# A change to a kernel

A Trainium2 kernel in Tile. Each change is traced through the code before it is run; then its result is given, and at the end why.

## The inputs

From the reference program:

~~~python
D_MODEL = 1024
BATCH = 1
SEQ = 512
DEPTH = 1
N_META = 16
GRID_W = 64
Q_BLOCK = 128
EPS = 1e-6
A_HEADS = 8
A_HEAD_DIM = 64
A_QK_WIDTH = A_HEADS * 2 * A_HEAD_DIM
A_V_WIDTH = A_HEADS * 2 * A_HEAD_DIM
B_HEADS = 8
B_KV_HEADS = 2
B_GROUP = B_HEADS // B_KV_HEADS
B_HEAD_DIM = 128
B_Q_WIDTH = B_HEADS * B_HEAD_DIM
B_KV_WIDTH = B_KV_HEADS * B_HEAD_DIM
ROPE_THETA = 10000.0
SPLITS = (A_QK_WIDTH, A_QK_WIDTH, A_V_WIDTH, B_Q_WIDTH, B_KV_WIDTH, B_KV_WIDTH, D_MODEL, D_MODEL)
IN_WIDTH = sum(SPLITS)
N_EXPERTS = 16
EXPERT_FF = 512
CAPACITY_FACTOR = 2
kernel_name = 'hybrid_diffattn_axialgqa_ecmoe_encoder'
_drawn_inputs = setup_inputs
def setup_inputs(seed: int = 0) -> dict:
    key = jax.random.key(seed)
    ks = jax.random.split(key, 24)
    f32 = jnp.float32
    def nrm(k, shape, scale):
        return jax.random.normal(k, shape, f32) * scale
    def gain(k, shape):
        return 1.0 + 0.02 * jax.random.normal(k, shape, f32)
    return {
        'x': nrm(ks[0], (BATCH, SEQ, D_MODEL), 1.0),
        'meta_tokens': nrm(ks[1], (N_META, D_MODEL), 1.0),
        'g_mix': gain(ks[2], (DEPTH, D_MODEL)),
        'w_in': nrm(ks[3], (DEPTH, D_MODEL, IN_WIDTH), D_MODEL ** -0.5),
        'lambda_q1': nrm(ks[4], (DEPTH, A_HEAD_DIM), 0.1),
        'lambda_k1': nrm(ks[5], (DEPTH, A_HEAD_DIM), 0.1),
        'lambda_q2': nrm(ks[6], (DEPTH, A_HEAD_DIM), 0.1),
        'lambda_k2': nrm(ks[7], (DEPTH, A_HEAD_DIM), 0.1),
        'g_subln': gain(ks[8], (DEPTH, 2 * A_HEAD_DIM)),
        'g_qnorm': gain(ks[9], (DEPTH, B_HEAD_DIM)),
        'g_knorm': gain(ks[10], (DEPTH, B_HEAD_DIM)),
        'w_branch_a': nrm(ks[11], (DEPTH, A_V_WIDTH, D_MODEL), A_V_WIDTH ** -0.5),
        'w_branch_b': nrm(ks[12], (DEPTH, B_Q_WIDTH, D_MODEL), B_Q_WIDTH ** -0.5),
        'w_out': nrm(ks[13], (DEPTH, D_MODEL, D_MODEL), D_MODEL ** -0.5),
        'g_ffn': gain(ks[14], (DEPTH, D_MODEL)),
        'w_router': nrm(ks[15], (DEPTH, D_MODEL, N_EXPERTS), D_MODEL ** -0.5),
        'w_gate': nrm(ks[16], (DEPTH, N_EXPERTS, D_MODEL, EXPERT_FF), D_MODEL ** -0.5),
        'w_up': nrm(ks[17], (DEPTH, N_EXPERTS, D_MODEL, EXPERT_FF), D_MODEL ** -0.5),
        'w_down': nrm(ks[18], (DEPTH, N_EXPERTS, EXPERT_FF, D_MODEL), EXPERT_FF ** -0.5),
        'g_final': gain(ks[19], (D_MODEL,)),
    }
def setup_inputs(seed=0):
    import zlib
    import numpy as np
    out = dict(_drawn_inputs(seed))
    spreads = {}
    factors = {'g_mix': 3.076,
     'lambda_k1': 3.209,
     'lambda_q2': 3.39,
     'g_subln': 4.672,
     'g_qnorm': 8.0,
     'g_knorm': 8.0,
     'g_ffn': 4.249,
     'g_final': 2.842}
    for name, (base, spread) in spreads.items():
        noise = np.random.default_rng([zlib.crc32(name.encode()), seed]).standard_normal(out[name].shape)
        drawn = base * np.exp(spread * noise) if base else spread * noise
        out[name] = __import__('jax').numpy.asarray(drawn.astype(out[name].dtype))
    for name, factor in factors.items():
        out[name] = (out[name] * factor).astype(out[name].dtype)
    return out
~~~

## The kernel

This version passes the check below.

~~~python
import math
from contextlib import ExitStack
import numpy as np
import concourse.bass as bass
import concourse.tile as tile
from concourse import mybir
from concourse._compat import with_exitstack
F32 = mybir.dt.float32
F32R = mybir.dt.float32r
U32 = mybir.dt.uint32
I32 = mybir.dt.int32
AF = mybir.ActivationFunctionType
OP = mybir.AluOpType
AX = mybir.AxisListType
PSUM = bass.MemoryType.PSUM
DRAM = bass.MemoryType.DRAM
P = 128
D = 1024
S = 512
M = 16
L = S + M
HL = L // 2
NC = D // P
NH = 8
EPS = 1e-6
GRID_W = 64
THETA = 10000.0
NE = 16
FF = 512
CAP = 2 * L // NE
LAM_INIT = 0.8 - 0.6 * math.exp(-0.0)
QT = [(128 * i, 128) for i in range(4)] + [(S, M)]
C_QA, C_KA, C_VA, C_QB, C_KB, C_VB, C_GA, C_GB = 0, 1024, 2048, 3072, 4096, 4352, 4608, 5632
def MANUAL(tc):
    return tc.manual_schedule()
def shape_constants():
    pos = np.concatenate([np.arange(M, L), np.arange(M)])
    dist = np.abs(pos[:S, None] - pos[None, :]).astype(np.float32)
    dist[:, S:] = 0.0
    bias = -4.0 * dist
    n = np.arange(S)
    row = np.concatenate([n // GRID_W, np.zeros(M)]).astype(np.float32)
    col = np.concatenate([n % GRID_W, np.zeros(M)]).astype(np.float32)
    half = 64
    inv = np.float32(THETA) ** (-np.arange(0, half, 2, dtype=np.float32) / np.float32(half))
    inv = inv.astype(np.float32)
    ar = (row[None, :] * inv[:, None]).astype(np.float32)
    ac = (col[None, :] * inv[:, None]).astype(np.float32)
    cr, sr, cc, sc = np.cos(ar), np.sin(ar), np.cos(ac), np.sin(ac)
    cosT = np.concatenate([cr, cr, cc, cc]).astype(np.float32)
    sinT = np.concatenate([-sr, sr, -sc, sc]).astype(np.float32)
    ident = np.eye(P, dtype=np.float32)
    return {"c_bias": bias, "c_cos": cosT, "c_sin": sinT, "c_ident": ident}
@with_exitstack
def block_kernel(ctx: ExitStack, tc: tile.TileContext, x, meta_tokens, g_mix, w_in,
                 lambda_q1, lambda_k1, lambda_q2, lambda_k2, g_subln, g_qnorm, g_knorm,
                 w_branch_a, w_branch_b, w_out, g_ffn, w_router, w_gate, w_up, w_down,
                 g_final, c_bias, c_cos, c_sin, c_ident, out):
    nc = tc.nc
    w_in = w_in[0]
    wa, wb, wo = w_branch_a[0], w_branch_b[0], w_out[0]
    w_router, w_gate, w_up, w_down = w_router[0], w_gate[0], w_up[0], w_down[0]
    xr = x[0]
    ctx.enter_context(MANUAL(tc))
    def bcast(ap, n):
        return bass.AP(tensor=ap.tensor, offset=ap.offset, ap=[[0, P], [1, n]])
    def column(ap, n):
        return bass.AP(tensor=ap.tensor, offset=ap.offset, ap=[[1, n], [1, 1]])
    const = ctx.enter_context(tc.tile_pool(name="const", bufs=1))
    dram = ctx.enter_context(tc.tile_pool(name="dram", bufs=1, space=DRAM))
    keep = ctx.enter_context(tc.tile_pool(name="keep", bufs=1))
    wk = ctx.enter_context(tc.tile_pool(name="wk", bufs=1))
    psum = ctx.enter_context(tc.tile_pool(name="psum", bufs=1, space=PSUM))
    acc = dram.tile([L, D], F32, name="acc")
    urow = dram.tile([L, D], F32, name="urow")
    xT = dram.tile([NC, P, L], F32, name="xT")
    ident = const.tile([P, P], F32, name="ident")
    ones = const.tile([P, 2], F32R, name="ones")
    onef = const.tile([P, 2], F32, name="onef")
    gcol = const.tile([P, 3], F32, name="gcol")
    gsub, gq, gk = gcol[:, 0:1], gcol[:, 1:2], gcol[:, 2:3]
    zero = const.tile([P, 1], F32, name="zero")
    nlam = const.tile([P, 1], F32, name="nlam")
    idxu = const.tile([CAP, NE], U32, name="idxu")
    affc = const.tile([CAP, NE], F32, name="affc")
    rows = [const.tile([2, 5 * P], F32, name=f"rows{i}") for i in range(2)]
    def pz(w=HL):
        return psum.tile([P, 512], F32, tag="z", bufs=2, name="pz")
    def psc():
        return psum.tile([P, 2, 512], F32, tag="s", bufs=2, name="psc")
    def ptr():
        return psum.tile([P, 512], F32, tag="t", bufs=2, name="ptr")
    clk = [0.0]
    tasks = []
    class Task:
        def __init__(self, gen, delay=0.0, holds=()):
            self.gen, self.ready, self.holds = gen, clk[0] + delay, set(holds)
            tasks.append(self)
        def step(self):
            try:
                delay, freed = next(self.gen)
                self.ready = clk[0] + delay
                self.holds -= set(freed)
                return True
            except StopIteration:
                tasks.remove(self)
                return False
    def tick():
        for t in list(tasks):
            if t in tasks and t.ready <= clk[0]:
                t.step()
    def flush(name):
        while True:
            held = [t for t in tasks if name in t.holds]
            if not held:
                return
            held[0].step()
    def ftile(tag, name, bufs=1, dt=F32, m=P, own=None):
        while True:
            held = [t for t in tasks if tag in t.holds and own not in t.holds]
            if len(held) < bufs:
                break
            held[0].step()
        return wk.tile([m, L], dt, tag=tag, bufs=bufs, name=name)
    def mm(out, lhsT, rhs, start, stop, **kw):
        nc.tensor.matmul(out, lhsT=lhsT, rhs=rhs, start=start, stop=stop, **kw)
        n = 1
        for d in rhs.shape[1:]:
            n *= d
        clk[0] += max(107.0, n / 2.4 + 2.5)
    def tr(out, in_):
        m = in_.shape[0]
        nc.tensor.transpose(out, in_, ident[:m, :m])
        clk[0] += m / 1.2
    def halves(ap):
        return ap.rearrange("p (a b) -> p a b", a=2)
    def chunks(ap, c=4):
        return ap.rearrange("p (c q) -> p c q", c=c)
    def half(hf):
        return slice(hf * HL, (hf + 1) * HL)
    def hi_lo(hi, lo, src):
        nc.scalar.copy(hi, src)
        nc.vector.tensor_sub(lo, src, hi.bitcast(F32))
    def rsqrt(y, a, t):
        nc.vector.tensor_scalar(y.bitcast(I32), a.bitcast(I32), -0.5, 1597463007.0, op0=OP.mult, op1=OP.add)
        nc.vector.tensor_scalar(a, a, -0.5, None, op0=OP.mult)
        for _ in range(3):
            nc.vector.tensor_mul(t, y, y)
            nc.vector.tensor_mul(t, t, a)
            nc.vector.scalar_tensor_tensor(y, t, 1.5, y, op0=OP.add, op1=OP.mult)
    def rstd_col(ss, m, n):
        c = wk.tile([P, 3], F32, tag="rs", bufs=2, name="rs")
        a, y, t = c[:m, 0:1], c[:m, 1:2], c[:m, 2:3]
        nc.vector.tensor_scalar(a, ss, 1.0 / n, EPS, op0=OP.mult, op1=OP.add)
        rsqrt(y, a, t)
        return y
    def drain(gen):
        for _ in gen:
            pass
    nc.sync.dma_start(ident, c_ident)
    u_h = keep.tile([P, NC, L], F32R, tag="u_h", name="u_h")
    u_l = keep.tile([P, NC, L], F32R, tag="u_l", name="u_l")
    stream = []
    loaded, split = {}, {}
    def load_weights(j):
        if j < len(stream) and j not in loaded:
            w, c0 = stream[j]
            raw = wk.tile([P, NC, P], F32, tag="wraw", bufs=3, name="wraw")
            nc.sync.dma_start(raw, w[:, c0:c0 + P].rearrange("(c p) f -> p c f", p=P))
            loaded[j] = raw
    def split_weights(j):
        if j < len(stream) and j not in split:
            load_weights(j)
            wh = wk.tile([P, NC, P], F32R, tag="wh", bufs=2, name="wh")
            wl = wk.tile([P, NC, P], F32R, tag="wl", bufs=2, name="wl")
            hi_lo(wh, wl, loaded[j])
            split[j] = wh, wl
            load_weights(j + 3)
    def project(j, sh, sl, evac, step=4):
        split_weights(j)
        wh, wl = split.pop(j)
        split[j] = None
        for hf in range(2):
            cs = half(hf)
            ps = pz()
            seq = [(a[:, c, :], b[:, c, cs]) for c in range(NC) for a, b in ((wh, sh), (wh, sl), (wl, sh))]
            for i, (a, b) in enumerate(seq):
                mm(ps[:, :HL], a, b, i == 0, i == len(seq) - 1)
                if i % step == step - 1 and i + 1 < len(seq):
                    yield
                if hf == 0 and i == len(seq) // 2:
                    split_weights(j + 1)
            evac(hf, cs, ps[:, :HL])
            yield
    order = []
    for h in range(NH):
        order += [("qa", w_in, C_QA + h * P), ("ka", w_in, C_KA + h * P), ("va", w_in, C_VA + h * P)]
    order += [("kb", w_in, C_KB), ("vb", w_in, C_VB), ("kb", w_in, C_KB + P), ("qb", w_in, C_QB)]
    for h in range(NH):
        if h + 1 < NH:
            order.append(("qb", w_in, C_QB + (h + 1) * P))
        if h == 0:
            order.append(("vb", w_in, C_VB + P))
        order += [("ga", w_in, C_GA + h * P), ("ya", wa, h * P)]
    for d in range(NC):
        if d == 0:
            order += [("gb", w_in, C_GB), ("gb", w_in, C_GB + P)]
        elif d > 1:
            order.append(("gb", w_in, C_GB + d * P))
        order.append(("yb", wb, d * P))
    for d in range(NC):
        order.append(("wo", wo, d * P))
    stream += [(w, c) for _, w, c in order]
    jof = {}
    seen = {}
    for j, (n, _, _) in enumerate(order):
        jof[n, seen.get(n, 0)] = j
        seen[n] = seen.get(n, 0) + 1
    sub = ExitStack()
    first = sub.enter_context(tc.tile_pool(name="first", bufs=2))
    gm = first.tile([P, D], F32, name="gm", bufs=1)
    nc.gpsimd.dma_start(gm, bcast(g_mix, D))
    hts = []
    for i, (q0, m) in enumerate(QT):
        ht = first.tile([P, D], F32, tag="ht", bufs=5, name="ht")
        nc.sync.dma_start(ht[:m], xr[q0:q0 + m, :] if q0 < S else meta_tokens)
        hts.append(ht)
    for j in range(3):
        load_weights(j)
    for i, (q0, m) in enumerate(QT):
        ht = hts[i]
        junk = first.tile([P, D], F32, tag="junk", name="junk")
        ss = first.tile([P, 1], F32, tag="ss", name="ss")
        nc.scalar.activation(junk[:m], ht[:m], AF.Square, accum_out=ss[:m])
        y = rstd_col(ss[:m], m, D)
        hn = first.tile([P, D], F32, tag="hn", name="hn")
        nc.vector.scalar_tensor_tensor(hn[:m], ht[:m], y, gm[:m], op0=OP.mult, op1=OP.mult)
        xt = first.tile([P, NC, P], F32, tag="xt", name="xt")
        for b in range(2):
            pt = ptr()
            for c in range(4):
                nc.tensor.transpose(pt[:, c * m:(c + 1) * m],
                                    ht[:m, (4 * b + c) * P:(4 * b + c + 1) * P], ident[:m, :m])
            nc.scalar.copy(xt[:, 4 * b:4 * b + 4, :m], chunks(pt[:, :4 * m]))
        nc.gpsimd.dma_start(xT[:, :, q0:q0 + m].rearrange("c p q -> p c q"), xt[:, :, :m])
        for b in range(2):
            pt = ptr()
            for c in range(4):
                nc.tensor.transpose(pt[:, c * m:(c + 1) * m],
                                    hn[:m, (4 * b + c) * P:(4 * b + c + 1) * P], ident[:m, :m])
            hi_lo(u_h[:, 4 * b:4 * b + 4, q0:q0 + m], u_l[:, 4 * b:4 * b + 4, q0:q0 + m], chunks(pt[:, :4 * m]))
    nc.vector.memset(onef, 1.0 / P)
    nc.vector.tensor_copy(ones, onef)
    nc.vector.memset(zero, 0.0)
    for r in rows:
        nc.vector.memset(r, 1.0)
    nc.gpsimd.dma_start(gsub, column(g_subln, P))
    nc.gpsimd.dma_start(gq, column(g_qnorm, P))
    nc.gpsimd.dma_start(gk, column(g_knorm, P))
    nc.vector.tensor_scalar(gsub, gsub, 1.0 - LAM_INIT, None, op0=OP.mult)
    lamv = first.tile([P, 4, 64], F32, name="lamv")
    for i, lv in enumerate((lambda_q1, lambda_k1, lambda_q2, lambda_k2)):
        nc.gpsimd.dma_start(lamv[:, i, :], bcast(lv, 64))
    lamp = first.tile([P, 2, 64], F32, name="lamp")
    lams = const.tile([P, 2], F32, name="lams")
    for i in range(2):
        nc.vector.tensor_mul(lamp[:, i, :], lamv[:, 2 * i, :], lamv[:, 2 * i + 1, :])
    nc.vector.reduce_sum(lams, lamp, axis=AX.X)
    nc.scalar.activation(lams, lams, AF.Exp)
    nc.vector.tensor_sub(nlam, lams[:, 1:2], lams[:, 0:1])
    nc.vector.tensor_scalar(nlam, nlam, -LAM_INIT, None, op0=OP.add)
    sub.close()
    biases = keep.tile([P, 2, 4, L], F32, tag="m1", name="biases")
    kbuf = keep.tile([P, 2, 2, L], F32R, tag="obf", name="kbuf")
    nc.gpsimd.dma_start(biases[:, 0], c_bias.rearrange("(i p) k -> p i k", p=P))
    oah = keep.tile([P, NH, L], F32R, tag="o_h", name="oah")
    oal = keep.tile([P, NH, L], F32R, tag="o_l", name="oal")
    st_b = ExitStack()
    at = st_b.enter_context(tc.tile_pool(name="at", bufs=1))
    pb = st_b.enter_context(tc.tile_pool(name="pb", bufs=1))
    cosT = pb.tile([P, L], F32, name="cosT")
    sinT = pb.tile([P, L], F32, name="sinT")
    nc.gpsimd.dma_start(cosT, c_cos)
    nc.gpsimd.dma_start(sinT, c_sin)
    def split_pair(tag, bufs=2):
        h = at.tile([P, L], F32R, tag=tag + "h", bufs=bufs, name=tag + "h")
        l = at.tile([P, L], F32R, tag=tag + "l", bufs=bufs, name=tag + "l")
        return h, l
    def proj_split(j, h, l):
        yield from project(j, u_h, u_l, lambda hf, cs, ps: hi_lo(h[:, cs], l[:, cs], ps))
    def values(j, v, name):
        box = {}
        def evac(hf, cs, ps):
            if hf == 0:
                box["z"] = ftile("f0", "zv", 2)
            nc.scalar.copy(box["z"][:, cs], ps)
        yield from project(j, u_h, u_l, evac)
        z = box["z"]
        vh, vl = v
        def turn():
            pt = ptr()
            for c in range(4):
                tr(pt[:, c * P:(c + 1) * P], z[:, c * P:(c + 1) * P])
            hi_lo(vh[:, :4, :], vl[:, :4, :], chunks(pt))
            yield 0, ()
            pt = ptr()
            tr(pt[:M, :P], z[:, S:])
            hi_lo(vh[:M, 4, :], vl[:M, 4, :], pt[:M, :P])
        Task(turn(), 700, ["f0", name])
    def v_tiles():
        return (at.tile([P, 5, P], F32R, tag="vh", bufs=2, name="vh"),
                at.tile([P, 5, P], F32R, tag="vl", bufs=2, name="vl"))
    def wt_tiles():
        return (at.tile([P, 4, L], F32R, tag="wth", name="wth"), at.tile([P, 4, L], F32R, tag="wtl", name="wtl"),
                at.tile([M, L], F32R, tag="wmh", name="wmh"), at.tile([M, L], F32R, tag="wml", name="wml"))
    def put_wt(wt, w, q0, m):
        th, tl, mh, ml = wt
        pt = ptr()
        for c in range(4):
            tr(pt[:, c * m:(c + 1) * m], w[:m, c * P:(c + 1) * P])
        pm = ptr()
        tr(pm[:M, :m], w[:m, S:])
        hi_lo(th[:, :, q0:q0 + m], tl[:, :, q0:q0 + m], chunks(pt[:, :4 * m]))
        hi_lo(mh[:, q0:q0 + m], ml[:, q0:q0 + m], pm[:M, :m])
    def apply_v(v, wt, hf):
        vh, vl = v
        th, tl, mh, ml = wt
        cs = half(hf)
        ps = pz()
        seq = [(a, b) for c in range(4) for a, b in (
            (vh[:, c, :], th[:, c, cs]), (vh[:, c, :], tl[:, c, cs]), (vl[:, c, :], th[:, c, cs]))]
        seq += [(vh[:M, 4, :], mh[:, cs]), (vh[:M, 4, :], ml[:, cs]), (vl[:M, 4, :], mh[:, cs])]
        for i, (a, b) in enumerate(seq):
            mm(ps[:, :HL], a, b, i == 0, i == len(seq) - 1)
        return ps[:, :HL]
    nrow = [0]
    def add_norm(sq, done, spread=None, holds=()):
        sh = ftile("sqh", "sqh", 1, F32R)
        sl = ftile("sql", "sql", 1, F32R)
        hi_lo(sh, sl, sq)
        Task(norm(sh, sl, done, spread), 2200, {"sqh", "sql", *holds})
    def norm(sh, sl, done, spread):
        row = rows[nrow[0] % 2]
        nrow[0] += 1
        for hf in range(2):
            cs = half(hf)
            ps = pz()
            mm(ps[:2, :HL], ones, sh[:, cs], True, False)
            mm(ps[:2, :HL], ones, sl[:, cs], False, True)
            nc.scalar.copy(row[:, cs], ps[:2, :HL])
        yield 1200, ("sqh", "sql")
        pt = ptr()
        for t in range(5):
            tr(pt[:, 2 * t:2 * t + 2], row[:, t * P:(t + 1) * P])
        c = wk.tile([P, 4, 5], F32, tag="nr", bufs=2, name="nr")
        a, y, t_ = c[:, 0, :], c[:, 1, :], c[:, 2, :]
        nc.vector.tensor_scalar(a, pt[:, :10].rearrange("p (t w) -> p t w", w=2)[:, :, 0], EPS, None, op0=OP.add)
        rsqrt(y, a, t_)
        if spread is None:
            done(c)
            return
        yield 2600, ()
        for hf in range(2):
            ps = pz()
            for k in range(4 * hf, 4 + hf):
                q0, m = QT[k]
                tr(ps[:, q0 % S:q0 % S + m], y[:m, k:k + 1].to_broadcast([m, P]))
            spread(hf, (slice(0, S), slice(S, L))[hf], ps[:, :(S, M)[hf]])
        done()
    def weigh(h, i, wt, combine, prev, after, tags=()):
        yield 0, ()
        w = combine()
        yield 1300, ()
        flush(prev)
        put_wt(wt, w, *QT[i])
        if after is not None:
            Task(after(), 1800, ["av", f"av{h}", *tags])
    def head_a(h, q, k, v, bias):
        qh, ql = q
        kh, kl = k
        wt = wt_tiles()
        flush(f"v{h}")
        def finish():
            o = ftile("f2", "oa", own=f"av{h}")
            sq = ftile("f3", "sqa", own=f"av{h}")
            for hf in range(2):
                ps = apply_v(v, wt, hf)
                nc.scalar.copy(o[:, half(hf)], ps)
                nc.scalar.activation(sq[:, half(hf)], ps, AF.Square)
                if hf == 0:
                    yield 0, ()
            def spread(hf, cs, rb):
                nc.vector.scalar_tensor_tensor(o[:, cs], o[:, cs], gsub, rb, op0=OP.mult, op1=OP.mult)
            add_norm(sq, lambda: hi_lo(oah[:, h, :], oal[:, h, :], o), spread, ["f2", "oa"])
        for i, (q0, m) in enumerate(QT):
            pss = [psc(), psc()]
            for hf in range(2):
                cs = half(hf)
                for n, (a, b) in enumerate(((qh, kh), (qh, kl), (ql, kh))):
                    for mp in range(2):
                        rs = slice(64 * mp, 64 * mp + 64)
                        mm(pss[mp][:m, hf, :HL], a[rs, q0:q0 + m], b[rs, cs], n == 0, n == 2)
            ls = at.tile([P, 4], F32, tag="ls", bufs=3, name="ls")
            pp = []
            for mp in range(2):
                sn = at.tile([P, L], F32, tag="sn", bufs=4, name="sn")
                nm = at.tile([P, 1], F32, tag="nm", bufs=4, name="nm")
                if i < 4:
                    bi = halves(bias[:, i, :])
                else:
                    bi = bass.AP(tensor=zero.tensor, offset=zero.offset,
                                 ap=[list(zero.ap[0]), [0, 2], [0, HL]])[:m]
                nc.vector.tensor_tensor_reduce(halves(sn[:m]), pss[mp][:m, :, :HL], bi, -0.125, 1e30,
                                               op0=OP.add, op1=OP.min, accum_out=nm[:m])
                nc.scalar.activation(sn[:m], sn[:m], AF.Exp, bias=nm[:m], scale=-1.0, accum_out=ls[:m, mp:mp + 1])
                pp.append(sn)
            def combine(ls=ls, pp=pp, m=m):
                nc.vector.reciprocal(ls[:m, 2:4], ls[:m, 0:2])
                nc.vector.tensor_scalar(pp[1][:m], pp[1][:m], ls[:m, 3:4], nlam[:m], op0=OP.mult, op1=OP.mult)
                nc.vector.scalar_tensor_tensor(pp[0][:m], pp[0][:m], ls[:m, 2:3], pp[1][:m],
                                               op0=OP.mult, op1=OP.add)
                return pp[0]
            hold = f"w{h}_{i}"
            Task(weigh(h, i, wt, combine, "av", finish if i == 4 else None, ("f2", "f3")),
                 2800, ["sn", hold])
            yield
    def proj_a(h, got):
        q = split_pair("q")
        k = kbuf[:, h % 2, 0, :], kbuf[:, h % 2, 1, :]
        v = v_tiles()
        got[h] = q, k, v
        yield from proj_split(jof["qa", h], *q)
        yield from proj_split(jof["ka", h], *k)
        yield from values(jof["va", h], v, f"v{h}")
    def mix(main, fill, steps, total):
        start = clk[0]
        for i, _ in enumerate(main):
            while fill is not None and clk[0] < start + (i + 1) * total / steps:
                try:
                    next(fill)
                except StopIteration:
                    fill = None
                tick()
        while fill is not None:
            try:
                next(fill)
            except StopIteration:
                fill = None
            tick()
    got = {}
    for _ in proj_a(0, got):
        tick()
    sc = P ** -0.5
    def rope(j, g, out_hl, cols, name=None):
        box = {}
        def evac(hf, cs, ps):
            if hf == 0:
                box["z"] = ftile("f0", "zb", 2)
                box["sq"] = ftile("f1", "sqb")
            z, sq = box["z"], box["sq"]
            nc.scalar.activation(z[:, cs], ps, AF.Copy, scale=g)
            nc.scalar.activation(sq[:, cs], ps, AF.Square)
        yield from project(j, u_h, u_l, evac)
        z, sq = box["z"], box["sq"]
        hi, lo = out_hl
        def rot(zp):
            yield 2600, ()
            nc.gpsimd.tensor_mul(zp, zp, sinT)
            nc.vector.tensor_mul(z, z, cosT)
            yield 1700, ()
            nc.vector.tensor_add(z, z, zp)
            if cols is not None:
                hi_lo(hi, lo, z)
        if cols is None:
            def spread(hf, cs, rb):
                if hf == 0:
                    flush("r" + name)
                nc.vector.tensor_mul(z[:, cs], z[:, cs], rb)
                nc.scalar.copy(hi[:, cs], z[:, cs])
                nc.vector.tensor_sub(lo[:, cs], z[:, cs], hi[:, cs].bitcast(F32))
            add_norm(sq, lambda: None, spread, ["f0", name])
        else:
            def done(c):
                nc.vector.tensor_scalar(cols[:, 0, :], c[:, 1, :], sc, None, op0=OP.mult)
                nc.vector.tensor_scalar(cols[:, 1, :], c[:, 1, :], -sc, None, op0=OP.mult)
            add_norm(sq, done, None, [name])
        zp = ftile("f1", "zp")
        for a, b in ((0, 32), (32, 0), (64, 96), (96, 64)):
            nc.scalar.dma_start(zp[a:a + 32], z[b:b + 32])
        Task(rot(zp), 0, ["f0", "f1", "r" + name, name])
    kb = [(pb.tile([P, L], F32R, name=f"kbh{n}"), pb.tile([P, L], F32R, name=f"kbl{n}")) for n in range(2)]
    vb = [None, None]
    qb = {}
    def proj_k(n):
        yield from rope(jof["kb", n], gk, kb[n], None, f"k{n}")
    def proj_v(n):
        vb[n] = v_tiles()
        yield from values(jof["vb", n], vb[n], f"vb{n}")
    def proj_q(h):
        q = split_pair("q")
        cols = at.tile([P, 2, 5], F32, tag="cols", bufs=2, name="cols")
        qb[h] = q, cols
        yield from rope(jof["qb", h], gq, q, cols, f"q{h}")
    def chain(*gens):
        for g in gens:
            yield from g
    T_PROJ = 48 * 112.5
    T_A = 8 * 5 * 12 * 112.5 / 8 + 2500 + 3400 + 1200
    T_B = T_A - 5 * 6 * 112.5 - 600
    for h in range(NH):
        if h + 1 < NH:
            nc.gpsimd.tensor_scalar(biases[:, (h + 1) % 2], biases[:, h % 2], 0.5, None, op0=OP.mult)
            fill = proj_a(h + 1, got)
            total = 3 * T_PROJ + 545
        else:
            fill = chain(proj_k(0), proj_v(0), proj_k(1), proj_q(0))
            total = 4 * T_PROJ + 3000
        mix(head_a(h, *got[h], biases[:, h % 2]), fill, 5, total + T_A)
    obf = keep.tile([P, NH, L], F32, tag="obf", name="obf")
    m1 = keep.tile([P, NC, L], F32, tag="m1", name="m1")
    def head_b(h):
        (qh, ql), cols = qb[h]
        flush(f"q{h}")
        if h % 4 == 0:
            flush(f"k{h // 4}")
        kh, kl = kb[h // 4]
        v = vb[h // 4]
        wt = wt_tiles()
        def finish():
            if h % 4 == 0:
                flush(f"vb{h // 4}")
            for hf in range(2):
                nc.scalar.copy(obf[:, h, half(hf)], apply_v(v, wt, hf))
                if hf == 0:
                    yield 0, ()
        for i, (q0, m) in enumerate(QT):
            ps = psc()
            for hf in range(2):
                cs = half(hf)
                for n, (a, b) in enumerate(((qh, kh), (qh, kl), (ql, kh))):
                    mm(ps[:m, hf, :HL], a[:, q0:q0 + m], b[:, cs], n == 0, n == 2)
            nm = at.tile([P, 2], F32, tag="nmb", bufs=2, name="nmb")
            ls = at.tile([P, 4], F32, tag="ls", bufs=3, name="ls")
            p = at.tile([P, L], F32, tag="sn", bufs=4, name="pb")
            nc.vector.tensor_reduce(nm[:m, 0:1], ps[:m, :, :HL], axis=AX.XY, op=OP.max)
            nc.vector.tensor_mul(nm[:m, 1:2], nm[:m, 0:1], cols[:m, 1, i:i + 1])
            nc.scalar.activation(halves(p[:m]), ps[:m, :, :HL], AF.Exp, bias=nm[:m, 1:2],
                                 scale=cols[:m, 0, i:i + 1], accum_out=ls[:m, 0:1])
            def combine(ls=ls, p=p, m=m):
                nc.vector.reciprocal(ls[:m, 1:2], ls[:m, 0:1])
                nc.vector.tensor_scalar(p[:m], p[:m], ls[:m, 1:2], None, op0=OP.mult)
                return p
            Task(weigh(h, i, wt, combine, "av", finish if i == 4 else None), 1900, ["sn"])
            yield
    def gate(j, tag="f2", bufs=1):
        box = {}
        def evac(hf, cs, ps):
            if hf == 0:
                box["g"] = ftile(tag, "gate", bufs)
            nc.scalar.activation(box["g"][:, cs], ps, AF.Tanh, scale=0.5)
        yield from project(j, u_h, u_l, evac)
        return box["g"]
    def branch_a(d):
        g = yield from gate(jof["ga", d])
        def evac(hf, cs, ps):
            nc.vector.scalar_tensor_tensor(m1[:, d, cs], g[:, cs], 1.0, ps, op0=OP.add, op1=OP.mult)
        if d == 0:
            flush("av7")
            flush("oa")
        yield from project(jof["ya", d], oah, oal, evac)
    gates_b = {}
    def gate_b(d):
        gates_b[d] = yield from gate(jof["gb", d], *(("f0", 2) if d == 1 else ("f2", 1)))
    for h in range(NH):
        if h + 1 < NH:
            fill = chain(proj_q(h + 1), *([proj_v(1)] if h == 0 else []), branch_a(h))
        else:
            fill = chain(branch_a(h), gate_b(0))
        mix(head_b(h), fill, 5, (3 + (h == 0)) * T_PROJ + T_B)
    def through(gen):
        for _ in gen:
            tick()
    through(gate_b(1))
    flush("sn")
    flush("av")
    assert not tasks
    st_b.close()
    pc = ctx.enter_context(tc.tile_pool(name="pc", bufs=1))
    mg_h = pc.tile([P, NC, L], F32R, tag="mg_h", name="mg_h")
    mg_l = pc.tile([P, NC, L], F32R, tag="mg_l", name="mg_l")
    obh = keep.tile([P, NH, L], F32R, tag="o_h", name="obh")
    obl = keep.tile([P, NH, L], F32R, tag="o_l", name="obl")
    for h in range(NH):
        hi_lo(obh[:, h, :], obl[:, h, :], obf[:, h, :])
    for d in range(NC):
        if d not in gates_b:
            drain(gate_b(d))
        g = gates_b[d]
        box = {}
        def evac(hf, cs, ps):
            if hf == 0:
                box["t"] = ftile("f3", "ybt")
            t = box["t"]
            nc.vector.scalar_tensor_tensor(t[:, cs], g[:, cs], 1.0, ps, op0=OP.add, op1=OP.mult)
            nc.vector.tensor_add(t[:, cs], t[:, cs], m1[:, d, cs])
            nc.scalar.activation(mg_h[:, d, cs], t[:, cs], AF.Copy, scale=0.5)
            nc.vector.scalar_tensor_tensor(mg_l[:, d, cs], t[:, cs], 0.5, mg_h[:, d, cs].bitcast(F32),
                                           op0=OP.mult, op1=OP.subtract)
        drain(project(jof["yb", d], obh, obl, evac))
    wrf = pc.tile([P, NC, NE], F32, name="wrf")
    nc.gpsimd.dma_start(wrf, w_router.rearrange("(c p) e -> p c e", p=P))
    gfc = pc.tile([P, NC], F32, name="gfc")
    nc.gpsimd.dma_start(gfc, bass.AP(tensor=g_ffn.tensor, offset=g_ffn.offset, ap=[[1, P], [P, NC]]))
    wr = pc.tile([P, NC, 2 * NE], F32R, name="wr")
    for c in range(NC):
        nc.vector.tensor_scalar(wrf[:, c, :], wrf[:, c, :], gfc[:, c:c + 1], None, op0=OP.mult)
    hi_lo(wr[:, :, :NE], wr[:, :, NE:], wrf)
    h2T = keep.tile([P, NC, L], F32, tag="m1", name="h2T")
    plg = psc()
    pss = psc()
    routed = []
    def route(d):
        box = {}
        def tiles():
            xt = ftile("f0", "xt2", 2)
            nc.gpsimd.dma_start(xt, xT[d])
            hh = ftile("sqh", "hh", 1, F32R)
            hl = ftile("sql", "hl", 1, F32R)
            qq = ftile("f2", "qq")
            qh = ftile("f1", "qqh", 1, F32R)
            ql = ftile("f3", "qql", 1, F32R)
            return xt, hh, hl, qq, qh, ql
        f, e = d == 0, d == NC - 1
        def sums(hf):
            cs = half(hf)
            xt, hh, hl, qq, qh, ql = box["t"]
            if not e:
                nc.tensor.matmul(plg[:2 * NE, hf, :HL], lhsT=wr[:, d, :], rhs=hh[:, cs], start=f, stop=False)
            nc.tensor.matmul(plg[:NE, hf, :HL], lhsT=wr[:, d, :NE], rhs=hl[:, cs], start=False, stop=False,
                             skip_group_check=True)
            if e:
                nc.tensor.matmul(plg[:2 * NE, hf, :HL], lhsT=wr[:, d, :], rhs=hh[:, cs], start=False, stop=True)
            nc.tensor.matmul(pss[:2, hf, :HL], lhsT=ones, rhs=qh[:, cs], start=f, stop=False)
            nc.tensor.matmul(pss[:2, hf, :HL], lhsT=ones, rhs=ql[:, cs], start=False, stop=e)
        def evac(hf, cs, ps):
            if hf == 0:
                box["t"] = tiles()
            xt, hh, hl, qq, qh, ql = box["t"]
            nc.vector.tensor_add(h2T[:, d, cs], ps, xt[:, cs])
            hi_lo(hh[:, cs], hl[:, cs], h2T[:, d, cs])
            nc.scalar.activation(qq[:, cs], h2T[:, d, cs], AF.Square)
            hi_lo(qh[:, cs], ql[:, cs], qq[:, cs])
            routed.append(lambda: sums(hf))
        return evac
    for d in range(NC):
        g = project(jof["wo", d], mg_h, mg_l, route(d))
        for n, _ in enumerate(g):
            if n in (0, 2) and routed and d:
                routed.pop(0)()
    for r in routed:
        r()
    TQ, NT = 88, 6
    lgT = ftile("f0", "lgT", 2, m=2 * NE)
    ssT = ftile("f1", "ssT", m=2)
    nc.scalar.copy(halves(lgT), plg[:2 * NE, :, :HL])
    nc.vector.tensor_copy(halves(ssT), pss[:2, :, :HL])
    pt = ptr()
    W = 2 * NE + 2
    for t in range(NT):
        nc.tensor.transpose(pt[:TQ, t * W:t * W + 2 * NE], lgT[:, t * TQ:(t + 1) * TQ], ident[:2 * NE, :2 * NE])
        nc.tensor.transpose(pt[:TQ, t * W + 2 * NE:(t + 1) * W], ssT[:, t * TQ:(t + 1) * TQ], ident[:2, :2])
    ptv = pt[:TQ, :NT * W].rearrange("p (t w) -> p t w", t=NT)
    lg = pc.tile([TQ, NT, NE], F32, name="lg")
    cc = pc.tile([TQ, 4, NT], F32, name="cc")
    rs, mx, sm = cc[:, 1, :], cc[:, 2, :], cc[:, 3, :]
    nc.vector.tensor_scalar(cc[:, 0, :], ptv[:, :, 2 * NE], float(P) / D, EPS, op0=OP.mult, op1=OP.add)
    rsqrt(rs, cc[:, 0, :], mx)
    def wide(ap):
        return ap.unsqueeze(2).to_broadcast([TQ, NT, NE])
    nc.scalar.copy(lg, ptv[:, :, NE:2 * NE])
    nc.vector.tensor_add(lg, lg, ptv[:, :, :NE])
    nc.vector.tensor_mul(lg, lg, wide(rs))
    nc.vector.tensor_reduce(mx, lg, axis=AX.X, op=OP.max)
    nc.vector.tensor_sub(lg, lg, wide(mx))
    nc.scalar.activation(lg, lg, AF.Exp)
    nc.vector.reduce_sum(sm, lg, axis=AX.X)
    nc.vector.reciprocal(sm, sm)
    nc.vector.tensor_mul(lg, lg, wide(sm))
    affT = ftile("f2", "affT", m=NE)
    pf = psc()
    for t in range(NT):
        nc.tensor.transpose(pf[:NE, t // 3, (t % 3) * TQ:(t % 3 + 1) * TQ], lg[:, t, :], ident[:TQ, :TQ])
    nc.vector.tensor_copy(affT[:, M:M + HL], pf[:NE, 0, :HL])
    nc.scalar.copy(affT[:, M + HL:], pf[:NE, 1, :HL - M])
    nc.scalar.copy(affT[:, :M], pf[:NE, 1, HL - M:HL])
    mats = []
    for e in range(NE):
        if e == 0:
            mats += [(w_gate[0], NC, FF), (w_up[0], NC, FF)]
        if e + 1 < NE:
            mats.append((w_gate[e + 1], NC, FF))
        mats.append((w_down[e], 4, D))
        if e + 1 < NE:
            mats.append((w_up[e + 1], NC, FF))
    ring = [(keep, "u_h"), (keep, "u_l"), (keep, "o_h"), (keep, "o_l"), (keep, "obf"), (pc, "mg_h"), (pc, "mg_l"),
            (keep, "m1")]
    raws = {}
    def load_mat(n):
        if n < len(mats) and n not in raws:
            src, kc, f = mats[n]
            pool, tag = ring[n % len(ring)]
            raw = pool.tile([P, kc, f], F32, tag=tag, name="raw")
            nc.sync.dma_start(raw, src.rearrange("(c p) f -> p c f", p=P))
            raws[n] = raw.rearrange("p c f -> p (c f)")
    for n in range(7):
        load_mat(n)
    gf = wk.tile([P, D], F32, tag="wraw", bufs=3, name="gf")
    nc.gpsimd.dma_start(gf, bcast(g_ffn, D))
    for t in range(NT):
        h2 = pc.tile([TQ, D], F32, tag="xa", bufs=2, name="h2")
        u2 = pc.tile([TQ, D], F32, tag="xb", bufs=2, name="u2")
        for b in range(2):
            pt = ptr()
            for c in range(4):
                nc.tensor.transpose(pt[:TQ, c * P:(c + 1) * P], h2T[:, 4 * b + c, t * TQ:(t + 1) * TQ], ident)
            nc.scalar.copy(h2[:, 512 * b:512 * b + 512], pt[:TQ, :])
        nc.scalar.activation(u2, h2, AF.Copy, scale=rs[:, t:t + 1])
        nc.gpsimd.tensor_mul(u2, u2, gf[:TQ])
        n = TQ if t + 1 < NT else S - t * TQ
        for src, dst in ((h2, acc), (u2, urow)):
            nc.gpsimd.dma_start(dst[M + t * TQ:M + t * TQ + n, :], src[:n])
            if n < TQ:
                nc.gpsimd.dma_start(dst[:M, :], src[n:])
    rounds = (CAP + 7) // 8
    vals = pc.tile([NE, rounds * 8], F32, name="vals")
    idx = pc.tile([NE, rounds * 8], U32, name="idx")
    for r in range(rounds):
        rsl = slice(8 * r, 8 * r + 8)
        nc.vector.max(vals[:, rsl], affT)
        nc.vector.max_index(idx[:, rsl], vals[:, rsl], affT)
        if r + 1 < rounds:
            nc.vector.match_replace(affT, vals[:, rsl], affT, -1.0)
    idxf = pc.tile([NE, rounds * 8], F32, name="idxf")
    nc.vector.tensor_copy(idxf, idx)
    pt = ptr()
    nc.tensor.transpose(pt[:CAP, :NE], idxf[:, :CAP], ident[:NE, :NE])
    nc.vector.tensor_copy(idxu, pt[:CAP, :NE])
    pt = ptr()
    nc.tensor.transpose(pt[:CAP, :NE], vals[:, :CAP], ident[:NE, :NE])
    nc.vector.tensor_copy(affc, pt[:CAP, :NE])
    pieces = {}
    nsplit = [0]
    def split_piece(k):
        n, i = divmod(k, 4)
        if n >= len(mats) or k in pieces:
            return
        load_mat(n)
        src = raws[n][:, 1024 * i:1024 * (i + 1)]
        if k % 4 < 2:
            hi = wk.tile([P, 1024], F32R, tag="wh", bufs=2, name="eh")
            lo = wk.tile([P, 1024], F32R, tag="wl", bufs=2, name="el")
        else:
            hi = pc.tile([P, 1024], F32R, tag="xa", bufs=2, name="eh2")
            lo = pc.tile([P, 1024], F32R, tag="xb", bufs=2, name="el2")
        hi_lo(hi, lo, src)
        pieces[k] = hi, lo
        if i == 3:
            load_mat(n + len(ring))
    LOOK = 3
    xsplit = {}
    def gather(e):
        if e >= NE:
            return
        xs = wk.tile([CAP, D], F32, tag="wraw", bufs=3, name="xs")
        nc.gpsimd.indirect_dma_start(out=xs, out_offset=None, in_=urow,
                                     in_offset=bass.IndirectOffsetOnAxis(ap=idxu[:, e:e + 1], axis=0))
        xsplit[e] = xs
    def spread_x(e):
        if e >= NE:
            return
        xs = xsplit[e]
        xh = wk.tile([P, NC, CAP], F32R, tag="f0", bufs=2, name="xh")
        xl = wk.tile([P, NC, CAP], F32R, tag=("f1", "f2")[e % 2], name="xl")
        for b in range(2):
            pt = ptr()
            for c in range(4):
                nc.tensor.transpose(pt[:, c * CAP:(c + 1) * CAP],
                                    xs[:, (4 * b + c) * P:(4 * b + c + 1) * P], ident[:CAP, :CAP])
            hi_lo(xh[:, 4 * b:4 * b + 4, :], xl[:, 4 * b:4 * b + 4, :], chunks(pt[:, :4 * CAP]))
        xsplit[e] = xh, xl
    kpos = [0]
    def ffn1(e, ps):
        xh, xl = xsplit[e]
        for i in range(4):
            k = kpos[0]
            kpos[0] += 1
            split_piece(k)
            split_piece(k + 1)
            hi, lo = pieces.pop(k)
            for j in range(2):
                c = 2 * i + j
                fs = slice(j * FF, (j + 1) * FF)
                for n, (a, b) in enumerate(((xh, hi), (xl, hi), (xh, lo))):
                    nc.tensor.matmul(ps[:CAP], lhsT=a[:, c, :], rhs=b[:, fs],
                                     start=(c == 0 and n == 0), stop=(c == NC - 1 and n == 2))
            for r in range(2, LOOK + 1):
                split_piece(k + r)
    def ffn2(hh, hl, py):
        for c in range(4):
            k = kpos[0]
            kpos[0] += 1
            split_piece(k)
            split_piece(k + 1)
            hi, lo = pieces.pop(k)
            for f in range(2):
                fs = slice(512 * f, 512 * f + 512)
                for n, (a, b) in enumerate(((hh, hi), (hl, hi), (hh, lo))):
                    nc.tensor.matmul(py[f][:CAP], lhsT=a[:, c, :], rhs=b[:, fs],
                                     start=(c == 0 and n == 0), stop=(c == 3 and n == 2))
            for r in range(2, LOOK + 1):
                split_piece(k + r)
    def pmoe(tag, bufs=1):
        return psum.tile([P, 512], F32, tag=tag, bufs=bufs, name="pm")
    for k in range(LOOK + 1):
        split_piece(k)
    gather(0)
    gather(1)
    spread_x(0)
    pgs = {0: psc()}
    ffn1(0, pgs[0][:, 0, :])
    ffn1(0, pgs[0][:, 1, :])
    for e in range(NE):
        pg = pgs.pop(e)
        hid = ftile("sqh", "hid", m=CAP)
        nc.scalar.activation(hid[:, :FF], pg[:CAP, 0, :], AF.Silu)
        nc.vector.tensor_mul(hid[:, :FF], hid[:, :FF], pg[:CAP, 1, :])
        if e + 1 < NE:
            spread_x(e + 1)
            gather(e + 2)
            pgs[e + 1] = psc()
            ffn1(e + 1, pgs[e + 1][:, 0, :])
        hh = wk.tile([P, 4, CAP], F32R, tag="sql", name="hh2")
        hl = wk.tile([P, 4, CAP], F32R, tag="f3", name="hl2")
        pt = ptr()
        for c in range(4):
            nc.tensor.transpose(pt[:, c * CAP:(c + 1) * CAP], hid[:, c * P:(c + 1) * P], ident[:CAP, :CAP])
        hi_lo(hh, hl, chunks(pt[:, :4 * CAP]))
        py = [pz(), pz()]
        ffn2(hh, hl, py)
        ys = wk.tile([CAP, D], F32, tag="wraw", bufs=3, name="ys")
        for f in range(2):
            nc.scalar.activation(ys[:, 512 * f:512 * f + 512], py[f][:CAP], AF.Copy, scale=affc[:, e:e + 1])
        nc.gpsimd.indirect_dma_start(out=acc, out_offset=bass.IndirectOffsetOnAxis(ap=idxu[:, e:e + 1], axis=0),
                                     in_=ys, in_offset=None, compute_op=OP.add)
        if e + 1 < NE:
            ffn1(e + 1, pgs[e + 1][:, 1, :])
    gl = wk.tile([P, D], F32, tag="wraw", bufs=3, name="gl")
    nc.scalar.dma_start(gl, bcast(g_final, D))
    for i in range(4):
        pool, tag = ring[i]
        ht = pool.tile([P, D], F32, tag=tag, name="fh")
        nc.sync.dma_start(ht, acc[M + i * P:M + (i + 1) * P, :])
        ot = pc.tile([P, D], F32, tag="xa", bufs=2, name="fo")
        ss = wk.tile([P, 1], F32, tag="ss3", bufs=2, name="ss3")
        nc.scalar.activation(ot, ht, AF.Square, accum_out=ss)
        y = rstd_col(ss, P, D)
        nc.vector.scalar_tensor_tensor(ot, ht, y, gl, op0=OP.mult, op1=OP.mult)
        nc.sync.dma_start(out[0, i * P:(i + 1) * P, :], ot)
_INS = ['x', 'meta_tokens', 'g_mix', 'w_in', 'lambda_q1', 'lambda_k1', 'lambda_q2', 'lambda_k2',
        'g_subln', 'g_qnorm', 'g_knorm', 'w_branch_a', 'w_branch_b', 'w_out', 'g_ffn', 'w_router',
        'w_gate', 'w_up', 'w_down', 'g_final']
_OUTS = [((1, S, D), 'float32')]
def kernel(**inputs):
    import concourse.bacc as bacc
    from concourse.bass_utils import run_bass_kernel_spmd
    nc = bacc.Bacc("TRN2", target_bir_lowering=False, num_devices=1)
    arrays, args = {}, []
    feed = [(n, inputs[n]) for n in _INS] + list(shape_constants().items())
    for name, value in feed:
        a = np.ascontiguousarray(value)
        arrays[f"in_{name}_dram"] = a
        args.append(nc.dram_tensor(f"in_{name}_dram", a.shape, mybir.dt.from_np(a.dtype), kind="ExternalInput").ap())
    for i, (shape, dtype) in enumerate(_OUTS):
        dt = mybir.dt.from_np(np.dtype(dtype))
        args.append(nc.dram_tensor(f"out_{i}_dram", shape, dt, kind="ExternalOutput").ap())
    with tile.TileContext(nc) as tc:
        block_kernel(tc, *args)
    r = run_bass_kernel_spmd(nc, [arrays], core_ids=[0])
    return r.results[0]["out_0_dram"]
~~~

## The check

Each version is built for the chip and then run in the instruction-level simulator with its race detector on. The run must end, and the outputs must be finite and agree with the reference within bounds. A version can fail by a data race, a semaphore race, a deadlock, NaN or inf, wrong values, a read of memory that it has not written, or a refusal by the build. The simulator fills memory that was never written with NaN and refuses most reads of bytes that still belong to an earlier tile. Tile gives a tile its slot at its first write; tiles of one tag take their slots in the order in which the code first writes them, while other ready work may be reordered; a deadlock over slots is found when the kernel is built. The race detector takes semaphore waits and drains, with what follows from them, as order. Queue order serves between TensorE's matmuls and transposes, except in the row-tile case below; on another engine it does not order a compute instruction's write after an earlier compute instruction's read, whatever the distance. It also counts as data races, when nothing orders them, two engines on one PSUM bank and 32-partition quadrant, reads included; two matmuls from different row tiles of one tiling mode into one bank and quadrant; and two Pool instructions in which different Q7 cores both read or both write the same 16 partitions, the cores being counted from each operand's start partition. A wait on an engine's compute instruction covers its earlier compute instructions. Most reads of SBUF or PSUM bytes last written under another tensor's name are refused, padding included.

## Change 1, to the kernel above

~~~diff
--- before.py
+++ after.py
@@ -83,7 +83,10 @@
     nlam = const.tile([P, 1], F32, name="nlam")
     idxu = const.tile([CAP, NE], U32, name="idxu")
     affc = const.tile([CAP, NE], F32, name="affc")
-    rows = [const.tile([2, 5 * P], F32, name=f"rows{i}") for i in range(2)]
+    rows = [const.tile([2, L - 256], F32, name=f"rows{i}") for i in range(2)]
+    cols5 = [const.tile([P, 4, 5], F32, name=f"cols5{i}") for i in range(2)]
+    sel = const.tile([P, 2, 2], F32R, name="sel")
+    self32 = const.tile([P, 2, 2], F32, name="self32")
     def pz(w=HL):
         return psum.tile([P, 512], F32, tag="z", bufs=2, name="pz")
     def psc():
@@ -141,12 +144,13 @@
     def hi_lo(hi, lo, src):
         nc.scalar.copy(hi, src)
         nc.vector.tensor_sub(lo, src, hi.bitcast(F32))
-    def rsqrt(y, a, t):
+    def rsqrt(y, a, t, b=None):
+        b = a if b is None else b
         nc.vector.tensor_scalar(y.bitcast(I32), a.bitcast(I32), -0.5, 1597463007.0, op0=OP.mult, op1=OP.add)
-        nc.vector.tensor_scalar(a, a, -0.5, None, op0=OP.mult)
+        nc.vector.tensor_scalar(b, a, -0.5, None, op0=OP.mult)
         for _ in range(3):
             nc.vector.tensor_mul(t, y, y)
-            nc.vector.tensor_mul(t, t, a)
+            nc.vector.tensor_mul(t, t, b)
             nc.vector.scalar_tensor_tensor(y, t, 1.5, y, op0=OP.add, op1=OP.mult)
     def rstd_col(ss, m, n):
         c = wk.tile([P, 3], F32, tag="rs", bufs=2, name="rs")
@@ -195,12 +199,12 @@
     order = []
     for h in range(NH):
         order += [("qa", w_in, C_QA + h * P), ("ka", w_in, C_KA + h * P), ("va", w_in, C_VA + h * P)]
-    order += [("kb", w_in, C_KB), ("vb", w_in, C_VB), ("kb", w_in, C_KB + P), ("qb", w_in, C_QB)]
+    order += [("kb", w_in, C_KB), ("qb", w_in, C_QB), ("vb", w_in, C_VB)]
     for h in range(NH):
         if h + 1 < NH:
             order.append(("qb", w_in, C_QB + (h + 1) * P))
-        if h == 0:
-            order.append(("vb", w_in, C_VB + P))
+        if h in (0, 1):
+            order.append((("kb", w_in, C_KB + P), ("vb", w_in, C_VB + P))[h])
         order += [("ga", w_in, C_GA + h * P), ("ya", wa, h * P)]
     for d in range(NC):
         if d == 0:
@@ -252,8 +256,12 @@
     nc.vector.memset(onef, 1.0 / P)
     nc.vector.tensor_copy(ones, onef)
     nc.vector.memset(zero, 0.0)
-    for r in rows:
-        nc.vector.memset(r, 1.0)
+    nc.vector.memset(self32, 0.0)
+    for b in range(2):
+        nc.vector.memset(self32[:, b, b:b + 1], 1.0 / P)
+    nc.vector.tensor_copy(sel, self32)
+    for c in cols5:
+        nc.vector.memset(c, 1.0)
     nc.gpsimd.dma_start(gsub, column(g_subln, P))
     nc.gpsimd.dma_start(gq, column(g_qnorm, P))
     nc.gpsimd.dma_start(gk, column(g_knorm, P))
@@ -340,26 +348,28 @@
         hi_lo(sh, sl, sq)
         Task(norm(sh, sl, done, spread), 2200, {"sqh", "sql", *holds})
     def norm(sh, sl, done, spread):
-        row = rows[nrow[0] % 2]
+        i = nrow[0] % 2
         nrow[0] += 1
-        for hf in range(2):
-            cs = half(hf)
-            ps = pz()
-            mm(ps[:2, :HL], ones, sh[:, cs], True, False)
-            mm(ps[:2, :HL], ones, sl[:, cs], False, True)
-            nc.scalar.copy(row[:, cs], ps[:2, :HL])
-        yield 1200, ("sqh", "sql")
+        row, c = rows[i], cols5[i]
+        ps = pz()
+        seq = [(b, x[:, cs], n) for b, cs, n in ((1, slice(256, L), L - 256), (0, slice(0, 256), 256))
+               for x in (sh, sl)]
+        for k, (b, x, n) in enumerate(seq):
+            mm(ps[:2, :n], sel[:, b, :], x, k == 0, k == 3, skip_group_check=True)
+        nc.scalar.copy(row, ps[:2, :L - 256])
+        yield 900, ("sqh", "sql")
         pt = ptr()
-        for t in range(5):
-            tr(pt[:, 2 * t:2 * t + 2], row[:, t * P:(t + 1) * P])
-        c = wk.tile([P, 4, 5], F32, tag="nr", bufs=2, name="nr")
+        for t, (o, n) in enumerate(((0, 128), (128, 128), (256, 16))):
+            tr(pt[:n, 2 * t:2 * t + 2], row[:, o:o + n])
         a, y, t_ = c[:, 0, :], c[:, 1, :], c[:, 2, :]
-        nc.vector.tensor_scalar(a, pt[:, :10].rearrange("p (t w) -> p t w", w=2)[:, :, 0], EPS, None, op0=OP.add)
-        rsqrt(y, a, t_)
+        nc.vector.tensor_scalar(a[:, :4].rearrange("p (b t) -> p b t", b=2),
+                                pt[:, :4].rearrange("p (t b) -> p b t", b=2), EPS, None, op0=OP.add)
+        nc.vector.tensor_scalar(a[:M, 4:5], pt[:M, 5:6], EPS, None, op0=OP.add)
+        rsqrt(y, a, t_, c[:, 3, :])
         if spread is None:
             done(c)
             return
-        yield 2600, ()
+        yield 2800, ()
         for hf in range(2):
             ps = pz()
             for k in range(4 * hf, 4 + hf):
@@ -513,8 +523,8 @@
             fill = proj_a(h + 1, got)
             total = 3 * T_PROJ + 545
         else:
-            fill = chain(proj_k(0), proj_v(0), proj_k(1), proj_q(0))
-            total = 4 * T_PROJ + 3000
+            fill = chain(proj_k(0), proj_q(0), proj_v(0))
+            total = 3 * T_PROJ + 1500
         mix(head_a(h, *got[h], biases[:, h % 2]), fill, 5, total + T_A)
     obf = keep.tile([P, NH, L], F32, tag="obf", name="obf")
     m1 = keep.tile([P, NC, L], F32, tag="m1", name="m1")
@@ -573,10 +583,10 @@
         gates_b[d] = yield from gate(jof["gb", d], *(("f0", 2) if d == 1 else ("f2", 1)))
     for h in range(NH):
         if h + 1 < NH:
-            fill = chain(proj_q(h + 1), *([proj_v(1)] if h == 0 else []), branch_a(h))
+            fill = chain(proj_q(h + 1), *([(proj_k, proj_v)[h](1)] if h < 2 else []), branch_a(h))
         else:
             fill = chain(branch_a(h), gate_b(0))
-        mix(head_b(h), fill, 5, (3 + (h == 0)) * T_PROJ + T_B)
+        mix(head_b(h), fill, 5, (3 + (h < 2)) * T_PROJ + T_B)
     def through(gen):
         for _ in gen:
             tick()
~~~

### Trace

1. Hunks in order.
 - `rows` shrinks to [2, 272]; `cols5` (two [P,4,5]), `sel` and `self32` are new in pool const.
 - `rsqrt` gains an optional `b` for the -0.5·a product.
 - `order` moves qb0 ahead of vb0, kb1 to h=0 and vb1 to h=1.
 - Set-up memsets change.
 - `norm` uses one PSUM tile (tag z), `sel` weights, three transposes (tag t) and `cols5[i]` in place of tag nr.
 - Fills of the last A head and of B heads 0 and 1 change, and the totals of the last A head and of B head 1.

2. New names: who writes them first? `memset(self32, 0.0)`, then `memset(self32[:, b, b:b + 1], 1.0 / P)`, then `tensor_copy(sel, self32)`. sel[:,0,:] is (1/128, 0) and sel[:,1,:] is (0, 1/128). The copy into F32R is the form used for `ones`, which still exists for `route`. `cols5` is filled with 1.0. `rows` is no longer memset, but `nc.scalar.copy(row, ps[:2, :L - 256])` covers all 272 columns before any transpose. No byte is unwritten here.

3. The four matmuls of `norm`, by k:
 - k=0: sel[:,1], sh[:,256:528], n=272, start. Partition 0 gets 0, partition 1 the high part.
 - k=1: the same columns with sl, adding.
 - k=2: sel[:,0], sh[:,0:256], n=256, no start. Bits of columns 0–255 are set, so it adds; partition 1 gets +0.
 - k=3: sl, stop.

 Partition 0 then holds the means of tokens 0–255 in columns 0–255 and 0 beyond; partition 1 holds tokens 256–527. The output is 1088 bytes, inside one 2 KiB bank. By the Trainium skill's PSUM page, a matmul without `first_mm` adds where the bit is set and overwrites where it is clear, so this sum is right.

4. Columns 256–271 never see `stop=True`. Does that make the read illegal? The PSUM page states that `last_mm` has no observable effect, and every one of these calls passes `skip_group_check=True`. What the builder does with that keyword beyond its name is not printed; a small doubt stays.

5. Transposes: `(0,128),(128,128),(256,16)`, each in_ [2,n], out [n,2], identity [2,2].
 - pt columns 0,1: tokens 0–127 and 256–383.
 - pt columns 2,3: tokens 128–255 and 384–511.
 - pt columns 4,5 on 16 partitions: zeros and tokens 512–527.

 The copy maps output (b t) from input (t b): a[0]=col 0, a[1]=col 2, a[2]=col 1, a[3]=col 3. Those are token tiles 0 to 3 in order. `a[:M, 4:5]` comes from column 5. All 128 partitions of columns 0–3 and 16 of column 5 were written, so no unwritten PSUM is read.

6. Is a[16:,4] safe in `rsqrt`? It holds 1.0 from set-up. Previously `a` was overwritten by -0.5·a; now `b=c[:,3,:]` takes that product, so 1.0 survives every reuse and y there is finite. The loop uses `t*b`, which is the same Newton step. Callers without `b` get `b = a`. Values hold.

7. Can `cols5[i]` be overwritten while an earlier norm still needs y? There are two sets and `nrow` alternates at each norm's first step. y lives from the second step to the spread, 2800 later. Overwriting needs the norm after next to reach its second step in that window. Busiest run: oa6, kb0, qb0, then oa7. With kb0's add at T, its first step is T+2200, second T+3100, spread about T+5900, or sooner when forced. qb0's add is near T+5400, its second step near T+8500. oa6 and kb0 are over by then. For q norms `done(c)` consumes c in the same step. Later B norms are one projection (5400) or more apart. In head_b(0), qb1 then kb1 alternate sets, with at most oa7 before them. Program order stays right, and Tile tracks the accesses of a persistent tile, so waits order the write after the transposes.

8. Weight order against consumption. `project` pops split[j] and prepares j+1.
 - Last A head: kb0, qb0, vb0; fill is `chain(proj_k(0), proj_q(0), proj_v(0))`.
 - h=0: qb1, kb1, ga0, ya0; fill proj_q(1), `(proj_k, proj_v)[0](1)`, branch_a(0).
 - h=1: qb2, vb1, ga1, ya1; fill proj_q(2), proj_v(1), branch_a(1).
 - h=2: qb3, ga2, ya2; unchanged. h=7: ga7, ya7, then gb0.

 `jof["kb",1]` and `jof["vb",1]` count occurrences and give the moved entries. They agree throughout.

9. Readers of moved results. head_b(0) flushes q0 and k0; its finish flushes vb0. head_b(4) takes kb[1] and vb[1], with flush of k1 and vb1; both are issued by h=1. Tag vh, two slots: vb0 follows v6, vb1 follows v7, whose finish is flushed by `flush("av7")` in branch_a(0), before proj_v(1). Later than before, hence easier.

10. Tag f0, two slots: kb0, qb0, vb0, qb1, kb1, qb2, vb1. At qb0's z, kb0's norm and rot both hold f0, count 2, so `ftile` steps the norm; its spread flushes rk0 and finishes rot. Could this close a cycle over tag z, since qb0's `ps` is still unread inside evac? The spread takes its two z tiles one after the other. Each is read by multiply and copies before the next is written, and slots come from a free pool, so the slot beside `ps` serves both. At vb0's zv, near T+8100, kb0's norm is gone and only qb0's rot can hold f0: one slot free. At kb1's z, vb0's turn (700) is long over. At vb1's zv only qb2's rot remains.

11. f1: qb0's and kb1's sq wait on the earlier rot by `ftile`. sqh/sql: released after the first yield, when all four matmuls reading them are already issued. Tag q: qb0 takes q6's slot, qb1 takes q7's; head_a(7) is fully issued before proj_q(1).

12. PSUM conflicts: only TensorE writes, then a ScalarE copy or VectorE reads, on tracked tiles. The transposes all start at row partition 0, so one row tile. Operands are legal: PSUM input and SBUF output for the two `tensor_scalar`, all at start partition 0. Space falls: each `rows` loses 1472 bytes, while cols5 replaces nr.

13. Weighing: no fault was met. Riskiest access is the read of `ps[:2, :L - 256]` after matmuls of unequal width, closed by k=0 writing all 272 columns and by `skip_group_check=True`. Next comes the reuse of `cols5`, closed by the spacing of step 7. The forecast is that this version should pass, with a residual doubt on the group check and slot order.

Verdict before the run: it passes the check (chance of passing: 87 in 100).

### Result

The version passed the check.

## Why change 1 passed

A near version produced NaN or inf:

~~~text
NonfiniteError: cols50_84 has 112 nan elements, 17.5%
~~~

From that version to this one:

~~~diff
--- before.py
+++ after.py
@@ -85,5 +85,5 @@
     affc = const.tile([CAP, NE], F32, name="affc")
     rows = [const.tile([2, L - 256], F32, name=f"rows{i}") for i in range(2)]
-    cols5 = [const.tile([P, 3, 5], F32, name=f"cols5{i}") for i in range(2)]
+    cols5 = [const.tile([P, 4, 5], F32, name=f"cols5{i}") for i in range(2)]
     sel = const.tile([P, 2, 2], F32R, name="sel")
     self32 = const.tile([P, 2, 2], F32, name="self32")
@@ -145,10 +145,11 @@
         nc.scalar.copy(hi, src)
         nc.vector.tensor_sub(lo, src, hi.bitcast(F32))
-    def rsqrt(y, a, t):
+    def rsqrt(y, a, t, b=None):
+        b = a if b is None else b
         nc.vector.tensor_scalar(y.bitcast(I32), a.bitcast(I32), -0.5, 1597463007.0, op0=OP.mult, op1=OP.add)
-        nc.vector.tensor_scalar(a, a, -0.5, None, op0=OP.mult)
+        nc.vector.tensor_scalar(b, a, -0.5, None, op0=OP.mult)
         for _ in range(3):
             nc.vector.tensor_mul(t, y, y)
-            nc.vector.tensor_mul(t, t, a)
+            nc.vector.tensor_mul(t, t, b)
             nc.vector.scalar_tensor_tensor(y, t, 1.5, y, op0=OP.add, op1=OP.mult)
     def rstd_col(ss, m, n):
@@ -365,5 +366,5 @@
                                 pt[:, :4].rearrange("p (t b) -> p b t", b=2), EPS, None, op0=OP.add)
         nc.vector.tensor_scalar(a[:M, 4:5], pt[:M, 5:6], EPS, None, op0=OP.add)
-        rsqrt(y, a, t_)
+        rsqrt(y, a, t_, c[:, 3, :])
         if spread is None:
             done(c)
~~~

The easiest place to break was column 4 of `a` on partitions 16 to 127. After set-up, only `nc.vector.tensor_scalar(a[:M, 4:5], ...)` writes that column, on 16 partitions, yet `rsqrt` runs over all 128. The set-up `memset(c, 1.0)` must therefore survive every call; `rsqrt(y, a, t_, c[:, 3, :])` ensures it by sending -0.5·a to a fourth row.

The near version scaled `a` in place. After one use the idle column holds -0.5. On the second use its bits read as int32 are -1090519040; times -0.5 plus 1597463007 gives 2142722527, above 2139095040, the pattern of +inf, so `y` is NaN at once. The message fits: 128 - 16 = 112 elements of 128·5 = 640, which is 17.5%, in `cols50`, the first set. The instruction is not named; `y` on the second use is likely.

Those NaN lie where `y[:m, k:k + 1]` and `cols[:m, ...]` never read, so the near version met the check's ban on NaN on the way. The rule comes from the code's arithmetic and the message. The kernel before the change scaled in place too, but rewrote all of `a` each call from `rows` padded with 1.0.

On a chip. No chip run of this version is shown, and a pass in the simulator leaves that open.

The trace in hindsight. The forecast was right. Step 6 decided it: "now `b=c[:,3,:]` takes that product, so 1.0 survives every reuse and y there is finite". It did not work out what the second use would give without that row; the near run shows NaN. Two details are wrong without bearing on the result. In step 10, only the `tensor_mul` in `spread` reads the PSUM tile; the copy and subtraction after it read `z`. In step 11, `sq` of qb0 has no rot left to wait for, since the f0 request just before it never returns while the rot of kb0 is pending; for kb1 the wait is real. Step 4's doubt over `skip_group_check=True` is settled for the build and simulator: the unequal widths are accepted. Step 7's spacing rests on estimated task times; the pass agrees with it, but other schedules were not run.

To carry over. When a scratch tile is initialised once and later only partly rewritten, check every in-place operation over its idle elements and work the second use by hand, bit-level steps included.
